# A change to a kernel

A Trainium2 kernel in raw Bass. Each change is traced through the code before it is run; then its result is given, and at the end why.

## The inputs

From the reference program:

~~~python
D_MODEL = 1024
BATCH = 1
SEQ = 256
DEPTH = 2
D_MIX = D_MODEL
S5_WIDTH = D_MIX // 2
S5_GROUP_CH = 16
S5_GROUPS = S5_WIDTH // S5_GROUP_CH
S5_STATE = 64
S5_CHUNK = 128
GLA_WIDTH = D_MIX - S5_WIDTH
GLA_HEADS = 4
GLA_DK = GLA_WIDTH // 2
GLA_HEAD_K = GLA_DK // GLA_HEADS
GLA_HEAD_V = GLA_WIDTH // GLA_HEADS
GLA_GATE_RANK = 16
GLA_GATE_TAU = 16.0
GLA_CHUNK = 64
IN_SPLITS = (S5_WIDTH, S5_WIDTH + GLA_DK, S5_WIDTH + 2 * GLA_DK, S5_WIDTH + 2 * GLA_DK + GLA_WIDTH, S5_WIDTH + 2 * GLA_DK + 2 * GLA_WIDTH)
IN_COLS = S5_WIDTH + 2 * GLA_DK + 2 * GLA_WIDTH + GLA_GATE_RANK
D_FF = 7 * D_MODEL // 2
N_EXPERTS = 8
TOP_K = 2
N_DENSE = (DEPTH + 1) // 2
N_MOE = DEPTH // 2
DN_ALPHA = (2.0 * DEPTH) ** 0.25
DN_BETA = (8.0 * DEPTH) ** -0.25
N_MOD = 6
MOD_STD = 0.1
LN_EPS = 1e-5
RMS_EPS = 1e-6
CHUNK = 64
Q_BLOCK = 128
N_MEM = 256
EPS = 1e-6
DA_HEADS = 4
DA_DIM = 64
DA_VDIM = 2 * DA_DIM
SB_HEADS = 4
SB_DIM = 64
MLA_HEADS = 4
MLA_NOPE = 64
MLA_ROPE = 32
MLA_V = 64
def setup_inputs(seed=0):
    out = dict(first_inputs(seed))
    for name, value in second_inputs(seed + 1).items():
        if name != "x":
            out[name + "_2"] = value
    return out
def setup_inputs(seed=0):
    import zlib
    import numpy as np
    out = dict(_drawn_inputs(seed))
    spreads = {}
    factors = {'mod_b': 2.893,
     's5_lam_re': 64.0,
     's5_lam_im': 40.216,
     's5_log_dt': 4.942,
     's5_b_re': 25.698,
     's5_b_im': 45.076,
     's5_c_re': 8.0,
     's5_c_im': 20.488,
     's5_b_glu': 8.0,
     'gla_b_alpha': 8.0,
     'gla_head_gain': 4.893,
     'moe_b_router': 3.514,
     'mix_norm_g_2': 3.693,
     'da_q_norm_g_2': 8.0,
     'da_k_norm_g_2': 8.0,
     'da_lambda_2': 2.681,
     'da_subln_g_2': 8.0,
     'sb_out_g_2': 8.0,
     'mla_cq_norm_g_2': 8.0,
     'mla_ckv_norm_g_2': 6.389,
     'mla_q_norm_g_2': 8.0,
     'mla_k_norm_g_2': 8.0,
     'mla_out_g_2': 8.0,
     'memx_norm_g_2': 8.0,
     'mem_norm_g_2': 8.0,
     'mem_q_norm_g_2': 8.0,
     'mem_k_norm_g_2': 8.0,
     'ffn_norm_g_2': 3.627}
    for name, (base, spread) in spreads.items():
        noise = np.random.default_rng([zlib.crc32(name.encode()), seed]).standard_normal(out[name].shape)
        drawn = base * np.exp(spread * noise) if base else spread * noise
        out[name] = jnp.asarray(drawn.astype(out[name].dtype))
    for name, factor in factors.items():
        out[name] = (out[name] * factor).astype(out[name].dtype)
    return out
~~~

## The kernel

This version passes the check below. Parts that the changes do not touch are left out, as marked.

~~~python
import math
import numpy as np
import concourse.bass as bass
from concourse import mybir
from contextlib import ExitStack
F32 = mybir.dt.float32
F32R = mybir.dt.float32r
ALU = mybir.AluOpType
ACT = mybir.ActivationFunctionType
AX = mybir.AxisListType
ADD, SUB, MUL, MAX, MIN = ALU.add, ALU.subtract, ALU.mult, ALU.max, ALU.min
D, F, L = 1024, 3584, 2
# ... lines 13 to 17 left out
NCV, CV = 4, 1024
AR_N = 14848
# ... lines 20 to 80 left out
    def then_inc(self, signal, step=None):
        assert self.told is None, (signal.name, step)
        dry = self.eng.e is None
        self.told = (signal, signal.count(step, dry))
        if not dry:
            self.raw.then_inc(signal.sem, signal.by)
        return self
class Engine:
# ... lines 89 to 96 left out
    def wait_ge(self, signal, count, step=None):
        if self.e is not None:
            self.wait(signal, signal.value(count, step))
# ... lines 100 to 128 left out
    def tt(self, o, a, b, op):
        return self.did(lambda: self.e.tensor_tensor(o, a, b, op))
    def ts(self, o, a, s1, s2, op0, op1=None):
        if s2 is None:
            return self.did(lambda: self.e.tensor_scalar(o, a, s1, None, op0))
        return self.did(lambda: self.e.tensor_scalar(o, a, s1, s2, op0, op1))
    def stt(self, o, a, s, b, op0, op1):
        return self.did(lambda: self.e.scalar_tensor_tensor(out=o, in0=a, scalar=s, in1=b, op0=op0, op1=op1))
    def red(self, o, a, op):
        return self.did(lambda: self.e.tensor_reduce(out=o, in_=a, op=op, axis=AX.X))
    def cp(self, o, a):
        return self.did(lambda: self.e.tensor_copy(o, a))
    def rcp(self, o, a):
        return self.did(lambda: self.e.reciprocal(o, a))
# ... lines 143 to 146 left out
    def top8(self, o, a):
        return self.did(lambda: self.e.max(o, a))
    def act(self, o, a, f, bias=0.0, scale=1.0, acc=None):
        if acc is None:
            return self.did(lambda: self.e.activation(o, a, f, bias=bias, scale=scale))
        return self.did(lambda: self.e.activation(o, a, f, bias=bias, scale=scale, accum_out=acc))
# ... lines 153 to 164 left out
        self.dst, self.src, self.slot, self.use = dst, src, slot, use
        self.parts, self.raw, self.before = [], None, None
class Part:
    def __init__(self, i, load, src, hi, lo, kk, k0, last):
        self.i, self.load, self.src, self.hi, self.lo, self.kk, self.k0, self.last = i, load, src, hi, lo, kk, k0, last
        self.prev, self.both, self.los = None, None, 0
class Weights:
# ... lines 172 to 180 left out
        self.loads, self.parts, self.of, self.raws = [], [], {}, {}
    def plan(self, key, src, kt, n, raw=None, ring=NCV, both=False):
# ... lines 183 to 185 left out
        for g in range(0, kt, kg):
# ... lines 187 to 199 left out
            kk = min(kn, CV // n)
# ... lines 201 to 223 left out
    def fetch(self, sp, loads):
        for ld in loads:
            if ld.before is not None:
                if ld.before.raw is not None:
                    sp.wait_ge(*ld.before.raw)
                else:
                    sp.wait_ge(self.lo, ld.before.parts[-1].los)
# ... lines 231 to 240 left out
    def los(self, v, n):
        for p in self.parts[self.next_lo:self.next_lo + n]:
            if p.both is not None:
                v.wait_ge(self.hi, p.i + 2)
                v.tt(p.both[2], p.both[0], p.both[1].bitcast(F32), SUB).then_inc(self.lo)
            elif p.i == 0 or p.los != self.parts[p.i - 1].los:
                v.wait_ge(self.hi, p.i + 1)
                v.tt(p.lo, p.src, p.hi.bitcast(F32), SUB).then_inc(self.lo)
        self.next_lo += n
def run(strand, pieces=None):
    if pieces is None:
        for _ in strand:
            pass
    else:
        for _ in range(pieces):
            next(strand, None)
# ... lines 257 to 287 left out
def build(nc, w):
    ctx = ExitStack()
    with ctx:
# ... lines 291 to 297 left out
        X = sb("X", 2048)[:, :].rearrange("p (t n) -> p t n", t=2)
# ... lines 299 to 301 left out
        with nc.sbuf_tensor("HF", [128, 4096], F32) as HF:
            pass
        HTR = sbr("HTR", 4096).rearrange("p (z n) -> p z n", z=2)
        with nc.sbuf_tensor("WF", [128, 2 * NCV * CV], F32) as WF:
            pass
        WH, WL = sbr("WH", NCV * CV), sbr("WL", NCV * CV)
        with nc.sbuf_tensor("MOD", [128, 6144], F32) as MOD:
# ... lines 309 to 317 left out
        with nc.sbuf_tensor("AR", [128, AR_N], F32) as AR:
# ... lines 319 to 323 left out
        SMALL = sb("SMALL", 720)
        FLAG = ctx.enter_context(nc.sbuf_tensor("FLAG", [128, 1], mybir.dt.int32))[:, :]
        PS = ctx.enter_context(nc.psum_tensor("PS", [128, 8, 512], F32))
# ... lines 327 to 330 left out
        COL = SMALL[:, 0:8]
        def bk(b):
            return PS[:, b, :]
        def sm(a, n):
            return SMALL[:, a:a + n]
# ... lines 336 to 346 left out
        CW = SMALL[:, 256:272].rearrange("p (e t) -> p e t", t=2)
        RK = SMALL[:, 304:320].rearrange("p (e t) -> p e t", t=2)
        SEL = SMALL[:, 320:336].rearrange("p (t e) -> p t e", t=2)
# ... lines 350 to 358 left out
        W = Weights(signal, "", RG, PAIRS)
# ... lines 360 to 366 left out
        def plan_moe(P):
            todo = [(e, n) for e in range(NE) for n in range(7)]
            for j in range(len(todo) + 1):
                if j < len(todo):
                    e, n = todo[j]
                    cs = slice(n * 512, (n + 1) * 512)
# ... lines 373 to 547 left out
        def v_h_mod(v, r, l, isc):
# ... lines 549 to 555 left out
            def low(q):
                v.wait_ge(hm_a, r, f"h{q}")
                v.tt(HT8[1][:, 2 * q:2 * q + 2, :], H[:, q % 2, 0:512].rearrange("p (k n) -> p k n", k=2),
                     HT8[0][:, 2 * q:2 * q + 2, :].bitcast(F32), SUB).then_inc(hm_v, f"l{q}")
# ... lines 560 to 568 left out
        def pe_project(pe, key, cols, first, ready, between=lambda j: None):
            ready(2)
            for j in range((cols + 511) // 512):
# ... lines 572 to 574 left out
                for p in W.of[(*key, j)]:
# ... lines 576 to 580 left out
                    for t in range(2):
                        for k in range(p.kk):
                            kk = p.k0 + k
# ... lines 584 to 588 left out
        def a_project(a, key, cols, PR, ahead, between=lambda j: None, scale=1.0, ready=lambda: None):
            for j in range((cols + 511) // 512):
                nb = min(512, cols - j * 512)
                parts = W.of[(*key, j)]
# ... lines 593 to 596 left out
                a.wait_ge(W.used, parts[-1].i + 1)
# ... lines 598 to 600 left out
        def v_project(v, key, cols, PR, ahead, between=lambda j: None, scale=1.0):
            for j in range((cols + 511) // 512):
                nb = min(512, cols - j * 512)
                parts = W.of[(*key, j)]
# ... lines 605 to 608 left out
                v.wait_ge(W.used, parts[-1].i + 1)
# ... lines 610 to 631 left out
        KE = WF[:, 1536:3072].rearrange("p (l n) -> p l n", l=NLEV)
# ... lines 633 to 646 left out
        def pe_gla(pe, l):
# ... lines 648 to 678 left out
            for c in range(2):
                def scores(i):
# ... lines 681 to 684 left out
                    for lev in range(7):
                        o = PS[:, 1, lev * 128:(lev + 1) * 128] if lev < 4 else PS[:, 2, (lev - 4) * 128:(lev - 3) * 128]
                        kk = KE[p0:p0 + 64, lev, tok(t)] if lev < 6 else kT[p0:p0 + 64, c, tok(t)]
# ... lines 688 to 725 left out
        def v_gla(v, l):
# ... lines 727 to 754 left out
            v.tt(T3, B3[:, :, 63:64].broadcast_to([128, 8, 64]), B3, SUB).then_inc(gla_v, "kd")
# ... lines 756 to 775 left out
            for c in range(2):
                def level(lev):
# ... lines 778 to 781 left out
                    v.tt(T4[:, :, 1, :], B4[:, :, 1, :], ref, SUB).then_inc(gla_v, f"lev{c}{lev}")
# ... lines 783 to 801 left out
                for i in range(4):
# ... lines 803 to 812 left out
                    v.red(SR[:, i % 2], SMX.rearrange("p (l i) -> p i l", l=7), ADD).then_inc(gla_v, f"SR{c}{i}")
# ... lines 814 to 825 left out
        def a_gla(a, l):
# ... lines 827 to 836 left out
            a.act(tA, bT, ACT.Exp).then_inc(gla_a, "eb")
            yield
            a.wait_ge(gla_v, l, "kd")
            a.act(tA, tA, ACT.Exp).then_inc(gla_a, "ekd")
            a.act(sm(48, 8), bT.rearrange("p c (m s) -> p (c m) s", s=64)[:, :, 63], ACT.Exp).then_inc(gla_a, "ebl")
            for c in range(2):
                for lev in range(NLEV):
# ... lines 844 to 848 left out
                    a.act(tB[:, lev % 2], tA[:, lev % 2], ACT.Exp).then_inc(gla_a, f"e{c}{lev}")
# ... lines 850 to 971 left out
        def a_s5_rows(a):
            yield
            a.wait_ge(s5_lam_in, 3)
            a.act(LDT, LDT, ACT.Exp).then_inc(sw_a, "dt")
# ... lines 976 to 1097 left out
        def pe_s5(pe, l):
# ... lines 1099 to 1120 left out
            for q in range(4):
# ... lines 1122 to 1129 left out
                x.then_inc(s5_pe, f"P{q}")
            for q in range(4):
# ... lines 1132 to 1141 left out
                pe.wait_ge(s5_v if q % 2 else s5_a, l, f"P{q}")
# ... lines 1143 to 1147 left out
        def v_s5(v, l):
# ... lines 1149 to 1171 left out
            v.tt(G1, G1, G3, SUB).then_inc(s5_v, "Hr")
# ... lines 1173 to 1175 left out
            for q in (1, 3):
                yield
                v.wait_ge(s5_pe, l, f"P{q}")
                v.cp(PO[q // 2][:, 1].rearrange("p s j h -> p j s h"), PS[0:63, 4 + q, :].rearrange("p (j s h) -> p j s h", j=4, s=4)).then_inc(s5_v, f"P{q}")
# ... lines 1180 to 1191 left out
        def a_s5(a, l):
# ... lines 1193 to 1203 left out
            for q in (0, 2):
                yield
                a.wait_ge(s5_pe, l, f"P{q}")
                a.act(PO[q // 2][:, 0].rearrange("p s j h -> p j s h"),
                      PS[0:63, 4 + q, :].rearrange("p (j s h) -> p j s h", j=4, s=4), ACT.Copy).then_inc(s5_a, f"P{q}")
# ... lines 1209 to 1235 left out
        def nothing(*_):
# ... lines 1237 to 1272 left out
        def pe_glu(pe, l):
# ... lines 1274 to 1280 left out
            for p in W.of["glu", l]:
# ... lines 1282 to 1284 left out
                for o in range(4):
                    for k in range(p.kk):
                        kk = p.k0 + k
# ... lines 1288 to 1294 left out
            for h in range(2):
                for p in W.of["w_out", l, h]:
# ... lines 1297 to 1300 left out
                    for t in range(2):
                        for k in range(p.kk):
                            kk = p.k0 + k
# ... lines 1304 to 1306 left out
        def v_glu(v, l):
            yield
            v.wait_ge(glu_a, l, "y")
            v.stt(yT[1], Y2, 0.5, yT[0].bitcast(F32), MUL, SUB).then_inc(glu_v, "y")
            for i, k0 in enumerate((0, 2)):
                yield
                v.wait_ge(glu_a, l, f"g{k0}")
                v.tt(gE[1][:, k0:k0 + 2, :], pair(i), gE[0][:, k0:k0 + 2, :].bitcast(F32), SUB).then_inc(glu_v, f"g{k0}")
# ... lines 1315 to 1344 left out
        def pe_matmul_out(pe, key, src, kt):
            for h in range(2):
                for p in W.of[(*key, h)]:
                    pe.wait_ge(W.lo, p.los)
                    for t in range(2):
                        for k in range(p.kk):
                            kk = p.k0 + k
# ... lines 1352 to 1357 left out
        def v_post_ln(v, r, gt, parts, acc=None):
            for h in range(2):
                c = slice(h * 512, (h + 1) * 512)
                if acc is None:
                    yield
                    v.wait_ge(W.used, parts[h].i + 1)
# ... lines 1364 to 1386 left out
        def v_ln_rest(v, r, to):
            v.wait_ge(ln_in, 2 * r + 2)
            for t in range(2):
# ... lines 1390 to 1392 left out
                if t:
                    x.then_inc(ln_v, "rest")
# ... lines 1395 to 1412 left out
        def a_ln_rows(a, l, name, after):
            if after is not None:
                a.wait_ge(ln_v, after, "rest")
# ... lines 1416 to 1423 left out
        def pe_out(pe, l):
            def x():
                yield from pe_glu(pe, l)
                def ready():
                    if l == 0:
                        pe.wait_ge(sw_v, 1, "jobK3")
                    else:
                        pe.wait_ge(rt_v, 0, "bias")
# ... lines 1432 to 1464 left out
        SG = AR[:, 2048:3072].rearrange("p (t n) -> p t n", t=2)
        AC = AR[:, 3072:4096].rearrange("p (t n) -> p t n", t=2)
        AT = [ATR[:, z * 1024:(z + 1) * 1024].rearrange("p (k n) -> p k n", k=4) for z in range(2)]
        ffn_pe, ffn_v, ffn_a = signal("ffn_pe"), signal("ffn_v"), signal("ffn_a")
        def pe_up(pe, parts, b0, ready, mid=None):
            for j, p in enumerate(parts):
                if j == 2 and mid is not None:
                    mid()
                pe.wait_ge(W.lo, p.los)
                for t in range(2):
                    for k in range(p.kk):
                        kk = p.k0 + k
                        ready(kk)
                        x = pe.mm3(PS[:, b0 + 2 * t, :], HT8[0][:, kk, tok(t)], HT8[1][:, kk, tok(t)], p.h3[:, k, :],
                                   p.l3[:, k, :], kk == 0, kk == 7)
                x.then_inc(W.used)
        def pe_down(pe, parts, r, first, last):
            for p in parts:
                pe.wait_ge(W.lo, p.los)
                i = p.k0
                for t in range(2):
                    pe.wait_ge(ffn_v, r, f"lo{t}")
                    for h in range(2):
                        c = slice(h * 512, (h + 1) * 512)
                        x = pe.mm3(PS[:, t * 2 + h, :], AT[0][:, i, tok(t)], AT[1][:, i, tok(t)], p.h3[:, 0, c], p.l3[:, 0, c],
                                   first and i == 0, last and i == 3)
                x.then_inc(W.used)
        def pe_ffn(pe, gate, up, down, nblk, r0, ready, sums=None):
            for n in range(nblk):
# ... lines 1494 to 1497 left out
                beside = n == sums
                pe_up(pe, W.of[gate(n)], 4, ready,
                      (lambda: pe_sums(pe, lambda: pe.wait_ge(ffn_v, r - 1, "lo0"))) if beside else None)
                if beside:
# ... lines 1502 to 1505 left out
                if up is not None:
                    pe_up(pe, W.of[up(n)], 5, ready)
# ... lines 1508 to 1515 left out
        def v_ffn(v, up, down, nblk, r0, between=nothing, beside=nothing):
            for n in range(nblk):
# ... lines 1518 to 1520 left out
                beside(n)
                if up is not None:
                    W.los(v, 4)
                for t in range(2):
# ... lines 1525 to 1527 left out
                    if up is None:
                        v.tt(AC[:, t], SG[:, t], SG[:, t], MUL).then_inc(ffn_v, f"ac{t}")
                    else:
                        v.wait_ge(W.used, W.of[up(n)][-1].i + 1)
# ... lines 1532 to 1534 left out
                for t in range(2):
                    v.wait_ge(ffn_a, r, f"hi{t}")
                    v.tt(AT[1][:, :, tok(t)], PS[:, 5 + 2 * t, :].rearrange("p (k n) -> p k n", k=4),
                         AT[0][:, :, tok(t)].bitcast(F32), SUB).then_inc(ffn_v, f"lo{t}")
            W.los(v, 4)
        def a_ffn(a, gate, up, down, nblk, r0, scale=lambda t: 1.0, ready=lambda: None, beside=nothing):
            for n in range(nblk):
                r = r0 + n
                W.his(a, 4)
                beside(n)
                a.wait_ge(W.used, W.of[gate(n)][-1].i + 1)
                ready()
                for t in range(2):
                    if n:
                        a.wait_ge(ffn_v, r - 1, f"ac{t}")
                    a.act(SG[:, t], PS[:, 4 + 2 * t, :], ACT.Relu if up is None else ACT.Silu,
                          scale=scale(t)).then_inc(ffn_a, f"sg{t}")
                if up is not None:
# ... lines 1553 to 1561 left out
        RW = AR[:, 14720:14784].rearrange("p (k e) -> p k e", k=8)
        RWR = [ATR[:, z * 64:(z + 1) * 64].rearrange("p (k e) -> p k e", k=8) for z in range(2)]
        RB = AR[:, 14784:14792]
# ... lines 1565 to 1567 left out
        rt_pe, rt_v, rt_a = signal("router_pe"), signal("router_v"), signal("router_a")
        bias_out, tb_in = signal("bias_out", by=16), signal("bias_tiles_in", by=16)
        flag_v = signal("flag_v")
        def a_second_in(a):
# ... lines 1572 to 1580 left out
            a.dma(RB, rowb(w["moe_b_router"][0, :])).then_inc(rt_in)
# ... lines 1582 to 1586 left out
        def v_second_in(v):
# ... lines 1588 to 1593 left out
            v.cp(BIAS, PS[0:8, 5, 0:384]).then_inc(rt_v, "bias")
            yield
            v.wait_ge(rt_a, 0, "rw")
            v.tt(RWR[1], RW, RWR[0].bitcast(F32), SUB).then_inc(rt_v, "rw")
        def a_second_out(a):
            yield
            a.wait_ge(rt_in, 2)
            a.act(RWR[0], RW, ACT.Copy).then_inc(rt_a, "rw")
            yield
            a.wait_ge(rt_v, 0, "bias")
            a.dma(scratch, BIAS).then_inc(bias_out)
        def pe_router(pe):
            pe.wait_ge(rt_v, 0, "rw")
            for t in range(2):
                for k in range(8):
                    x = pe.mm3(PS[:, t, 0:8], HT8[0][:, k, tok(t)], HT8[1][:, k, tok(t)], RWR[0][:, k, :], RWR[1][:, k, :],
                               k == 0, k == 7)
                x.then_inc(rt_pe, f"logits{t}")
            pe.wait_ge(rt_v, 0, "chosen")
            pe.mm(PS[:, 2, 0:8], UP, SEL[:, 0, :], True, True)
            pe.mm(PS[:, 2, 8:16], ONE, SEL[:, 0, :], True, False)
# ... lines 1615 to 1658 stand in the diff
        EAT = [ATR[:, z * 1024:(z + 1) * 1024].rearrange("p (u k n) -> p u k n", u=2, k=4) for z in range(2)]
        HE = [HTR[:, z, :].rearrange("p (u k n) -> p u k n", u=2, k=8) for z in range(2)]
        PP = AR[:, 4096:4608].rearrange("p (u t n) -> p u t n", u=2, t=2)
        GM = AR[:, 4608:5632].rearrange("p (g k n) -> p g k n", g=2, k=4)
        PT = PTR.rearrange("p (u n) -> p u n", u=2)
        DE = [DER[:, z * 1024:(z + 1) * 1024] for z in range(2)]
        moe_pe, moe_v, moe_a = signal("moe_pe"), signal("moe_v"), signal("moe_a")
        over_pe, over_v, over_a = signal("over_moe_pe"), signal("over_moe_v"), signal("over_moe_a")
        def pe_moe(pe, P, s_pe, s_v, s_a):
            def gather(e):
                u = e % 2
                pe.wait_ge(s_v, e, "pp")
                for g in range(2):
                    if e:
                        pe.wait_ge(s_a, e - 1, f"gm{g}")
                        if e > 1:
                            pe.wait_ge(s_v, e - 2, f"acc1{g}")
                        if g == 0:
                            pe.wait_ge(s_a, e - 1, "pt")
                    for k in range(4):
                        for t in range(2):
                            x = pe.mm(PS[:, 2 + g, k * 128:(k + 1) * 128], X[:, t, (g * 4 + k) * 128:(g * 4 + k + 1) * 128],
                                      PP[:, u, t], t == 0, t == 1)
                    x.then_inc(s_pe, f"ga{g}")
            def put_back(e):
                u = e % 2
                pe.wait_ge(s_a, e, "gm0")
# ... lines 1686 to 1696 stand in the diff
            def scatter(e):
                u = e % 2
                pe.wait_ge(s_a, e, "pt")
                for t in range(2):
                    for h in range(2):
                        c = slice(h * 512, (h + 1) * 512)
                        pe.wait_ge(s_v, e, f"de{h}")
                        if t:
                            pe.wait_ge(s_v, e, f"acc0{h}")
                        elif e:
                            pe.wait_ge(s_v, e - 1, f"acc1{h}")
                        pe.mm(PS[:, 2 + h, :], PT[:, u, tok(t)], DE[0][:, c], True, False)
                        pe.mm(PS[:, 2 + h, :], PT[:, u, tok(t)], DE[1][:, c], False, True).then_inc(s_pe, f"sc{t}{h}")
            def down(j):
                e, n = todo[j]
                for p in P.of["moe_down", e, n]:
                    pe.wait_ge(P.lo, p.los)
                    pe.wait_ge(s_v, j, "at")
                    if n == 0 and e:
                        for h in range(2):
                            pe.wait_ge(s_v, e - 1, f"de{h}")
                    i = p.k0
                    for h in range(2):
                        c = slice(h * 512, (h + 1) * 512)
                        x = pe.mm3(PS[:, h, :], EAT[0][:, j % 2, i, :], EAT[1][:, j % 2, i, :], p.h3[:, 0, c], p.l3[:, 0, c],
                                   n == 0 and i == 0, n == 6 and i == 3)
                    x.then_inc(P.used)
            gather(0)
# ... lines 1725 to 1736 stand in the diff
                if n == 3 and e + 1 < NE:
                    gather(e + 1)
                if n == 4 and e + 1 < NE:
                    put_back(e + 1)
                if n == 1 and e:
                    scatter(e - 1)
                if j:
                    down(j - 1)
                pe.wait_ge(s_v, j, "ac")
                for i in range(4):
                    x = pe.tr(PS[:, 4 + 2 * u, i * 128:(i + 1) * 128], EAC[:, u, i * 128:(i + 1) * 128], IDN)
# ... lines 1748 to 1754 stand in the diff
                if e > 1:
                    v.wait_ge(s_pe, e - 2, "pb")
                for t in range(2):
                    x = v.ts(PP[:, u, t], slots, RK[:, e, t:t + 1], None, ALU.is_equal)
                x.then_inc(s_v, "pp")
            def gather(e):
                u = e % 2
                for g in range(2):
                    v.wait_ge(s_a, e, f"he{g}")
                    v.tt(HE[1][:, u, g * 4:g * 4 + 4, :], GM[:, g], HE[0][:, u, g * 4:g * 4 + 4, :].bitcast(F32),
                         SUB).then_inc(s_v, f"he{g}")
            def scatter(e):
                for t in range(2):
                    for h in range(2):
                        c = slice(h * 512, (h + 1) * 512)
                        v.wait_ge(s_pe, e, f"sc{t}{h}")
                        v.stt(ACC[:, t, c], PS[:, 2 + h, :], CW[:, e, t:t + 1], ACC[:, t, c], MUL, ADD).then_inc(
                            s_v, f"acc{t}{h}")
            def results(e):
                for h in range(2):
                    c = slice(h * 512, (h + 1) * 512)
# ... lines 1776 to 1781 stand in the diff
                P.los(v, 8 if j else 4)
                v.wait_ge(s_a, j, "sg")
                v.wait_ge(P.used, P.of["moe_up", e, n][-1].i + 1)
                if j >= 2:
                    v.wait_ge(s_pe, j - 2, "at")
                v.tt(EAC[:, u], ESG[:, u], PS[:, 5 + 2 * u, :], MUL).then_inc(s_v, "ac")
                if n == 1 and e:
                    scatter(e - 1)
                P.los(v, 4)
                beside(e, n)
                if n == 0 and e:
# ... lines 1793 to 1797 left out
                v.wait_ge(s_a, j, "at")
                v.tt(EAT[1][:, u], four(4 + 2 * u), EAT[0][:, u].bitcast(F32), SUB).then_inc(s_v, "at")
            results(NE - 1)
            scatter(NE - 1)
        def a_moe(a, P, s_pe, s_v, s_a, beside=nothing):
            def gather(e):
                u = e % 2
                for g in range(2):
                    a.wait_ge(s_pe, e, f"ga{g}")
                    if e:
                        a.wait_ge(s_v, e - 1, f"he{g}")
                    for k in range(4):
                        c = 48 + 32 + g * 4 + k
# ... lines 1811 to 1817 stand in the diff
            def put_back(e):
                a.wait_ge(s_pe, e, "pb")
                if e > 1:
                    a.wait_ge(s_pe, e - 2, "sc11")
                a.act(PT[:, e % 2], PS[:, 2, 0:256], ACT.Copy).then_inc(s_a, "pt")
            def results(e):
                a.wait_ge(P.used, P.of["moe_down", e, 6][-1].i + 1)
                if e:
                    a.wait_ge(s_pe, e - 1, "sc11")
                for h in range(2):
                    a.act(DE[0][:, h * 512:(h + 1) * 512], PS[:, h, :], ACT.Copy).then_inc(s_a, f"de{h}")
            gather(0)
            put_back(0)
            for j, (e, n) in enumerate(todo):
                u = j % 2
                P.his(a, 4)
                a.wait_ge(P.used, P.of["moe_gate", e, n][-1].i + 1)
                if j >= 2:
                    a.wait_ge(s_v, j - 2, "ac")
                a.act(ESG[:, u], PS[:, 4 + 2 * u, :], ACT.Silu).then_inc(s_a, "sg")
                if j:
                    P.his(a, 4)
# ... lines 1840 to 1843 left out
                P.his(a, 4)
                beside(e, n)
                if n == 0 and e:
                    results(e - 1)
                if j >= 2:
                    a.wait_ge(P.used, P.of[("moe_down", *todo[j - 2])][-1].i + 1)
                a.wait_ge(s_pe, j, "at")
                a.act(EAT[0][:, u], four(4 + 2 * u), ACT.Copy).then_inc(s_a, "at")
            results(NE - 1)
        moe_ends = [0]
        def overflow(eng, key, program):
# ... lines 1855 to 1871 left out
            if eng.e is None:
# ... lines 1873 to 1882 left out
        PR2 = two(AR[:, 0:5440])
        ET = AR[:, 5440:7488].rearrange("p (m n) -> p m n", m=8)
        AM = AR[:, 7488:8512].rearrange("p (m n) -> p m n", m=4)
        AT2 = AR[:, 8512:9536].rearrange("p (u n) -> p u n", u=4)
        SCR_ALL = two(AR[:, 12800:14848])
# ... lines 1888 to 1916 left out
        def v_norm(v, r, gain, banks=(4, 5, 6, 7)):
            for i, k0 in enumerate(range(0, 8, 2)):
                v.wait_ge(nt_a, r, f"nh{i}")
                for k in range(2):
                    x = v.stt(HT8[1][:, k0 + k, :], PS[:, banks[i], k * 256:(k + 1) * 256], gain[:, k0 + k:k0 + k + 1],
                              HT8[0][:, k0 + k, :].bitcast(F32), MUL, SUB)
# ... lines 1923 to 1955 left out
        def pe_attend(pe, r, s_pe, s_v, s_a, qf, kf, wdt_of, v_of, sb_, tb, ob, E, A_T):
            for t in range(2):
                wdt = wdt_of(t)
                for i, m in enumerate(ORDER):
                    if t and i % 2 == 0:
                        yield
                        pe.wait_ge(s_a, r, f"c{t - 1}3")
                        pe.wait_ge(s_v, r, f"c{t - 1}2")
                        pe.wait_ge(s_a, r, f"ex{t - 1}3")
                    x = pe.mm(PS[:, sb_[i // 2], (i % 2) * wdt:(i % 2 + 1) * wdt], qf(m, t), kf(m, wdt), True, True)
                    x.then_inc(s_pe, f"s{t}{i}")
                for i in range(4):
                    yield
                    pe.wait_ge(s_a, r, f"ex{t}3" if sb_ == tb else f"ex{t}{i}")
                    if i >= 2:
                        pe.wait_ge(s_a if i % 2 else s_v, r, f"c{t}{i - 2}")
                    elif t and sb_ != tb:
                        pe.wait_ge(s_a if i % 2 else s_v, r, f"c{t - 1}{i + 2}")
                    for k in range(wdt // 128):
                        x = pe.tr(PS[:, tb[i % 2], k * 128:(k + 1) * 128], E[:, i, k * 128:(k + 1) * 128], IDN)
                    x.then_inc(s_pe, f"tr{t}{i}")
                    if i == 0 and t:
                        yield
                        pe.wait_ge(s_v, r, "o0")
                    if i:
                        yield
                        pv(pe, r, s_pe, s_v, s_a, t, i - 1, wdt, v_of, ob, A_T)
                yield
                pv(pe, r, s_pe, s_v, s_a, t, 3, wdt, v_of, ob, A_T)
        def pv(pe, r, s_pe, s_v, s_a, t, i, wdt, v_of, ob, A_T):
            pe.wait_ge(s_a if i % 2 else s_v, r, f"c{t}{i}")
# ... lines 1987 to 1989 left out
            x.then_inc(s_pe, f"pv{t}{i}")
        def v_attend(v, r, s_pe, s_v, s_a, st, wdt_of, hcol, mask, sb_, tb, ob, A_T, scale=None):
            mx, su = sm(st, 4), sm(st + 16, 4)
            for t in range(2):
                wdt = wdt_of(t)
                for b in range(2):
                    vw = PS[:, sb_[b], 0:2 * wdt].rearrange("p (m n) -> p m n", m=2)
                    yield
                    v.wait_ge(s_pe, r, f"s{t}{2 * b + 1}")
                    if mask:
                        v.ms(PS[0:64, sb_[b], 0:2 * wdt].rearrange("p (m n) -> p m n", m=2)[:, :, wdt - 64:wdt], NEG)
                    v.red(mx[:, 2 * b:2 * b + 2], vw, MAX)
# ... lines 2002 to 2006 left out
                x.then_inc(s_v, f"mx{t}")
                yield
                v.wait_ge(s_a, r, f"ex{t}3")
                v.rcp(su, su)
                for i in (0, 2):
                    yield
                    v.wait_ge(s_pe, r, f"tr{t}{i}")
                    if t:
                        v.wait_ge(s_pe, r, f"pv0{i}")
                    v.cp(A_T[:, i, 0:wdt], PS[:, tb[0], 0:wdt]).then_inc(s_v, f"c{t}{i}")
                yield
                v.wait_ge(s_pe, r, f"pv{t}3")
# ... lines 2019 to 2021 left out
        def a_attend(a, r, s_pe, s_v, s_a, st, wdt_of, sb_, tb, E, A_T, scale=None):
            mx, su = sm(st, 4), sm(st + 16, 4)
            for t in range(2):
                wdt = wdt_of(t)
                yield
                a.wait_ge(s_v, r, f"mx{t}")
                if t:
                    a.wait_ge(s_pe, r, "tr03")
                    a.wait_ge(s_v, r, "o0")
                for i in range(4):
                    a.act(E[:, i, 0:wdt], PS[:, sb_[i // 2], (i % 2) * wdt:(i % 2 + 1) * wdt], ACT.Exp, bias=mx[:, i:i + 1],
                          scale=1.0 if scale is None else sm(scale + 4 * t + ORDER[i], 1),
                          acc=su[:, i:i + 1]).then_inc(s_a, f"ex{t}{i}")
                for i in (1, 3):
                    yield
                    a.wait_ge(s_pe, r, f"tr{t}{i}")
                    if t:
                        a.wait_ge(s_pe, r, f"pv0{i}")
                    a.act(A_T[:, i, 0:wdt], PS[:, tb[1], 0:wdt], ACT.Copy).then_inc(s_a, f"c{t}{i}")
# ... lines 2041 to 2045 left out
        DST, D_AT = 64, 0
        lam_init = [0.8 - 0.6 * math.exp(-0.3 * l) for l in range(L)]
        def pe_diff(pe, l):
# ... lines 2049 to 2057 left out
            for t in range(2):
                wdt = 128 * (t + 1)
                per = 2 if t else 4
                for z in range(2):
# ... lines 2062 to 2066 left out
                    elif z:
                        yield
                        pe.wait_ge(da_a, l, f"ex{t}0")
# ... lines 2070 to 2097 left out
        def v_diff(v, l):
# ... lines 2099 to 2103 left out
            v.red(LAM, lsc, ADD).then_inc(da_v, "lam")
# ... lines 2105 to 2123 left out
            for t in range(2):
                wdt = 128 * (t + 1)
                per = 2 if t else 4
                for z in range(2):
                    mx = sm(DST + 4 * z, 4)
# ... lines 2129 to 2134 left out
                    v.ts(mx, mx, -1.0, None, MUL).then_inc(da_v, f"mx{t}{z}")
                s1, s2, r1 = sm(DST + 16, 4), sm(DST + 20, 4), sm(DST + 24, 4)
                yield
                v.wait_ge(da_a, l, f"ex{t}1")
# ... lines 2139 to 2161 left out
        def a_diff(a, l):
# ... lines 2163 to 2167 left out
            a.act(LAM, LAM, ACT.Exp).then_inc(da_a, "lam")
# ... lines 2169 to 2176 left out
            for t in range(2):
                wdt = 128 * (t + 1)
                per = 2 if t else 4
                for z in range(2):
                    yield
                    a.wait_ge(da_v, l, f"mx{t}{z}")
# ... lines 2183 to 2188 left out
                    x.then_inc(da_a, f"ex{t}{z}")
# ... lines 2190 to 2280 left out
        Z, LG, CS, SAT = (WF[:, 1024 * i:1024 * i + 1024].rearrange("p (m n) -> p m n", m=4) for i in range(2, 6))
# ... lines 2282 to 2327 left out
        def v_stick(v, l):
# ... lines 2329 to 2337 left out
            for t in range(2):
                wdt = 128 * (t + 1)
                zz, lg, cs = Z[:, :, 0:wdt], LG[:, :, 0:wdt], CS[:, :, 0:wdt]
# ... lines 2341 to 2349 left out
                v.tt(cs, cs, zz, ADD).then_inc(sb_v, f"e{t}")
# ... lines 2351 to 2366 left out
        def a_stick(a, l):
            for t in range(2):
                wdt = 128 * (t + 1)
                lg = LG[:, :, 0:wdt]
# ... lines 2371 to 2381 left out
                a.act(lg, lg, ACT.Ln, bias=1.0).then_inc(sb_a, f"l{t}")
                yield
                a.wait_ge(sb_v, l, f"e{t}")
                a.act(CS[:, :, 0:wdt], CS[:, :, 0:wdt], ACT.Exp).then_inc(sb_a, f"e{t}")
# ... lines 2386 to 2497 left out
        def a_latent(a, l):
# ... lines 2499 to 2509 left out
            a.act(LSC, AR[:, 12608:14144], ACT.Square).then_inc(la_a, "sq")
# ... lines 2511 to 2523 left out
        def v_heads(v, r, nb, dst, banks):
            for i, k0 in enumerate(range(0, nb, 2)):
                v.wait_ge(cat_a, r, f"h{nb}{k0}")
                v.tt(dst[1][:, k0:k0 + 2, :], pair(banks[i]), dst[0][:, k0:k0 + 2, :].bitcast(F32), SUB).then_inc(cat_v, f"l{nb}{k0}")
# ... lines 2528 to 2531 left out
        def v_add(v, parts):
            for h in range(2):
                v.wait_ge(W.used, parts[h].i + 1)
# ... lines 2535 to 2545 left out
        def pe_memory(pe, l):
            for p in W.of["mem_q", l]:
                pe.wait_ge(W.lo, p.los)
                for t in range(2):
                    for k in range(p.kk):
                        kk = p.k0 + k
                        pe.wait_ge(nt_v, 3 * l + 1, f"nl{kk // 2}")
# ... lines 2553 to 2602 left out
        def v_beside(v, n, rest):
            if n in (1, 2):
                run(rest, 2)
# ... lines 2606 to 2617 left out
        def ffn1():
            return (lambda n: ("gate", n)), (lambda n: ("up", n)), (lambda n: ("down", n))
# ... lines 2620 to 2645 left out
        def v_w_in(v, l):
            yield from v_h_mod(v, 2 * l, l, 1)
            rest = v_ln_rest(v, 1, X) if l else None
            yield from v_project(v, ("w_in", l), INC1, PR1, AHEAD1, (lambda j: run(rest, 1)) if l else (lambda j: None))
# ... lines 2650 to 2680 left out
        def pe_program(pe):
            pe.wait_ge(consts_in, 1)
            weave(pe, "start", p=pe_first(pe), r=pe_s5_first(pe))
            for l in range(L):
                if l:
                    run(pe_w_in(pe, 1))
# ... lines 2687 to 2693 left out
                else:
                    pe_router(pe)
                    pe_moe(pe, W, moe_pe, moe_v, moe_a)
                    overflow(pe, "pe", lambda: pe_moe(pe, OW, over_pe, over_v, over_a))
            pe.fence(ends)
            for l in range(L):
                pe.fence(ends)
                pe_norm(pe, 3 * l, lambda i: pe.wait_ge(add_v, 3 * l - 1, f"x{i // 2}") if l else None)
                run(pe_project(pe, ("w_in2", l), INC2, FIRST[2 + l], lambda k: pe.wait_ge(nt_v, 3 * l, f"nl{k // 2}")))
# ... lines 2703 to 2714 left out
        def v_program(v):
            v.ms(COL[:, 0:1], math.pi / 2)
            v.ms(COL[:, 1:2], 1.0)
            v.wait_ge(c_in, 1)
            v.ts(sm(16, 8), CB[:, 0:8], -80.0, None, MAX, None).then_inc(silu_v, "clamped")
            v.wait_ge(silu_a, 1)
            v.ts(sm(16, 8), sm(16, 8), 1.0, None, ADD)
            v.rcp(sm(16, 8), sm(16, 8))
# ... lines 2723 to 2729 left out
            for l in range(L):
                if l:
                    run(v_w_in(v, 1))
                v.fence(ends)
                v_mixers(v, l)
                v.fence(ends)
                v_out(v, l)
                v.fence(ends)
                if l == 0:
                    v_sums_clear(v)
                    s5w, rest = v_s5_out(v, 1), v_ln_rest(v, 0, X)
                    v_ffn(v, *ffn1()[1:], 7, 0, lambda: run(s5w, 1), lambda n: v_beside(v, n, rest))
                    run(v_post_ln(v, 1, GTF, [W.of["down", 6][-1]] * 2))
# ... lines 2743 to 2749 stand in the diff
            v.fence(ends)
            for l in range(L):
                v.fence(ends)
                v_norm(v, 3 * l, gcol(0, l))
                run(v_project(v, ("w_in2", l), INC2, PR2, AHEAD2, scale=rstd(1)))
                v.fence(ends)
                weave(v, f"attention{l}", b=v_stick(v, l), c=v_latent(v, l), d=v_diff(v, l), k=v_keys(v, l))
                v.fence(ends)
                W.los(v, 4)
                v_heads(v, l, 8, HT8, (4, 5, 6, 7))
                W.los(v, 8)
                v_add(v, [W.of["w_out2", l, h][-1] for h in range(2)])
# ... lines 2762 to 2767 left out
        def a_program(a):
            a.dma(KC[:, :], w["consts"]).then_inc(consts_in)
            a.wait_ge(silu_v, 0, "clamped")
            a.act(sm(16, 8), sm(16, 8), ACT.Exp, scale=-1.0).then_inc(silu_a)
# ... lines 2772 to 2777 left out
            for l in range(L):
                if l:
                    run(a_w_in(a, 1))
# ... lines 2781 to 2785 left out
                if l == 0:
                    a_ffn(a, *ffn1(), 7, 0, beside=lambda n: a_beside(a, n))
                else:
                    a_router(a)
                    a_moe(a, W, moe_pe, moe_v, moe_a, lambda e, n: a_ln_rows(a, 1, "ffn", 2) if (e, n) == (4, 5) else None)
                    overflow(a, "a", lambda: (OW.his(a, 4), a_moe(a, OW, over_pe, over_v, over_a)))
                    W.his(a, 4)
                run(a_post_ln(a, 2 * l + 1))
# ... lines 2794 to 2796 left out
            for l in range(L):
# ... lines 2798 to 2800 left out
                run(a_project(a, ("w_in2", l), INC2, PR2, AHEAD2, scale=rstd(0), ready=lambda: a.wait_ge(nt_v, 3 * l, "rs")))
# ... lines 2802 to 2848 left out
        assert W.next_hi >= len(W.parts) and W.next_lo >= len(W.parts)
# ... lines 2850 to 2888 left out
~~~

## The check

Each version is built for the chip and then run in the instruction-level simulator with its race detector on. The run must end, and the outputs must be finite and agree with the reference within bounds. A version can fail by a data race, a semaphore race, a deadlock, NaN or inf, wrong values, a read of memory that it has not written, or a refusal by the build. The simulator fills memory that was never written with NaN and refuses most reads of bytes that still belong to an earlier tile.

## Change 1, to the kernel above

~~~diff
--- before.py
+++ after.py
@@ -1615,44 +1615,46 @@
             pe.mm(PS[:, 2, 8:16], UP, SEL[:, 1, :], False, True)
             pe.mm(PS[:, 2, 16:24], ONE, SEL[:, 0, :], True, False)
             pe.mm(PS[:, 2, 16:24], ONE, SEL[:, 1, :], False, True).then_inc(rt_pe, "ranks")
+        RT_EX = AR[:, 8576:8594].rearrange("p (t n) -> p t n", t=2)
         def v_router(v):
             one8 = COL[:, 1:2].broadcast_to([128, 8])
-            lg, mx, gt_, eq, cs, ex = (AR[:, 8528 + i * 8:8536 + i * 8] for i in range(6))
+            gt_, eq, cs = (AR[:, 8528 + i * 8:8536 + i * 8] for i in range(3))
+            lg, mx = ([AR[:, 8600 + 16 * i + 8 * t:8608 + 16 * i + 8 * t] for t in range(2)] for i in range(2))
             for t in range(2):
                 v.wait_ge(rt_pe, 0, f"logits{t}")
-                v.tt(lg, PS[:, t, 0:8], RB, ADD)
-                v.top8(mx, lg)
-                v.ts(gt_, lg, mx[:, 1:2], None, ALU.is_gt)
-                v.ts(eq, lg, mx[:, 1:2], None, ALU.is_equal)
+                v.tt(lg[t], PS[:, t, 0:8], RB, ADD)
+                v.top8(mx[t], lg[t])
+                v.ts(gt_, lg[t], mx[t][:, 1:2], None, ALU.is_gt)
+                v.ts(eq, lg[t], mx[t][:, 1:2], None, ALU.is_equal)
                 v.scan(cs, one8, eq)
                 v.red(sm(280, 1), gt_, ADD)
                 v.ts(cs, cs, sm(280, 1), 2.0, ADD, ALU.is_le)
                 v.tt(eq, eq, cs, MUL)
-                v.tt(gt_, gt_, eq, ADD)
-                v.ts(ex, lg, mx[:, 0:1], None, SUB)
-                v.tt(sm(281, 1), mx[:, 1:2], mx[:, 0:1], SUB).then_inc(rt_v, f"less{t}")
-                v.wait_ge(rt_a, 0, f"exp{t}")
-                v.ts(sm(281, 1), sm(281, 1), 1.0, None, ADD)
-                v.rcp(sm(281, 1), sm(281, 1))
-                x = v.tt(SEL[:, t, :], gt_, one8, MUL)
-                if t:
-                    x.then_inc(rt_v, "chosen")
-                v.tt(gt_, gt_, ex, MUL)
-                v.ts(CW[:, :, t], gt_, sm(281, 1), None, MUL)
+                x = v.tt(SEL[:, t, :], gt_, eq, ADD)
+            x.then_inc(rt_v, "chosen")
+            for t in range(2):
+                v.ts(RT_EX[:, t, 0:8], lg[t], mx[t][:, 0:1], None, SUB)
+                x = v.tt(RT_EX[:, t, 8:9], mx[t][:, 1:2], mx[t][:, 0:1], SUB)
+            x.then_inc(rt_v, "less")
             v.wait_ge(rt_pe, 0, "ranks")
             for t in range(2):
                 v.ts(RK[:, :, t], PS[:, 2, t * 8:t * 8 + 8], 1.0, None, ADD)
                 v.tt(RK[:, :, t], RK[:, :, t], SEL[:, t, :], MUL)
                 v.ts(RK[:, :, t], RK[:, :, t], -1.0, None, ADD)
+        def v_shares(v):
             v.red(sm(282, 1), PS[:, 2, 16:24], MAX)
             v.ts(FLAG, sm(282, 1), 128.0, None, ALU.is_gt).then_inc(flag_v)
             v.ms(ACC, 0.0)
+            v.wait_ge(rt_a, 0, "exp")
+            for t in range(2):
+                v.ts(sm(280, 1), RT_EX[:, t, 8:9], 1.0, None, ADD)
+                v.rcp(sm(280, 1), sm(280, 1))
+                v.tt(RT_EX[:, t, 0:8], RT_EX[:, t, 0:8], SEL[:, t, :], MUL)
+                v.ts(CW[:, :, t], RT_EX[:, t, 0:8], sm(280, 1), None, MUL)
         def a_router(a):
-            ex = AR[:, 8568:8576]
-            for t in range(2):
-                a.wait_ge(rt_v, 0, f"less{t}")
-                a.act(ex, ex, ACT.Exp)
-                a.act(sm(281, 1), sm(281, 1), ACT.Exp).then_inc(rt_a, f"exp{t}")
+            a.act(AR[:, 8595:8596], COL[:, 1:2], ACT.Exp)
+            a.wait_ge(rt_v, 0, "less")
+            a.act(RT_EX, RT_EX, ACT.Exp).then_inc(rt_a, "exp")
         todo = [(e, n) for e in range(NE) for n in range(7)]
         ESG = AR[:, 2048:3072].rearrange("p (u n) -> p u n", u=2)
         EAC = AR[:, 3072:4096].rearrange("p (u n) -> p u n", u=2)
@@ -1686,11 +1688,13 @@
                 for t in range(2):
                     x = pe.tr(PS[:, 2, tok(t)], PP[:, u, t], IDN)
                 x.then_inc(s_pe, "pb")
-            def up(parts, b, u):
+            def up(parts, b, u, begun=None):
                 for p in parts:
                     pe.wait_ge(P.lo, p.los)
                     for k in range(p.kk):
                         kk = p.k0 + k
+                        if begun is not None and kk % 4 == 0:
+                            pe.wait_ge(s_v, begun, f"he{kk // 4}")
                         x = pe.mm3(PS[:, b, :], HE[0][:, u, kk, :], HE[1][:, u, kk, :], p.h3[:, k, :], p.l3[:, k, :], kk == 0,
                                    kk == 7)
                     x.then_inc(P.used)
@@ -1725,12 +1729,9 @@
             put_back(0)
             for j, (e, n) in enumerate(todo):
                 u = j % 2
-                if n == 0:
-                    for g in range(2):
-                        pe.wait_ge(s_v, e, f"he{g}")
                 if j >= 2:
                     pe.wait_ge(s_v, j - 2, "at")
-                up(P.of["moe_gate", e, n], 4 + 2 * u, e % 2)
+                up(P.of["moe_gate", e, n], 4 + 2 * u, e % 2, e if n == 0 else None)
                 if j >= 2:
                     pe.wait_ge(s_v, j - 2, "ac")
                 up(P.of["moe_up", e, n], 5 + 2 * u, e % 2)
@@ -1748,7 +1749,7 @@
                 x.then_inc(s_pe, "at")
             down(len(todo) - 1)
             scatter(NE - 1)
-        def v_moe(v, P, s_pe, s_v, s_a, part, beside=nothing):
+        def v_moe(v, P, s_pe, s_v, s_a, part, beside=nothing, first=nothing):
             slots = KC[:, K_IOTA + 128 * part:K_IOTA + 128 * part + 128]
             def choose(e):
                 u = e % 2
@@ -1776,6 +1777,7 @@
                     v.wait_ge(s_a, e, f"de{h}")
                     v.tt(DE[1][:, c], PS[:, h, :], DE[0][:, c].bitcast(F32), SUB).then_inc(s_v, f"de{h}")
             choose(0)
+            first()
             gather(0)
             for j, (e, n) in enumerate(todo):
                 u = j % 2
@@ -1811,7 +1813,6 @@
                         x = a.act(GM[:, g, k, :], PS[:, 2 + g, k * 128:(k + 1) * 128], ACT.Identity, scale=MC[:, c:c + 1],
                                   bias=MC[:, c - 8:c - 7])
                     x.then_inc(s_a, f"gm{g}")
-                for g in range(2):
                     if e >= 2:
                         a.wait_ge(P.used, P.of["moe_up", e - 2, 6][-1].i + 1)
                     a.act(HE[0][:, u, g * 4:g * 4 + 4, :], GM[:, g], ACT.Copy).then_inc(s_a, f"he{g}")
@@ -2743,7 +2744,8 @@
                 else:
                     v_router(v)
                     rest = v_ln_rest(v, 2, H)
-                    v_moe(v, W, moe_pe, moe_v, moe_a, 0, lambda e, n: run(rest, 1) if n == 5 else None)
+                    v_moe(v, W, moe_pe, moe_v, moe_a, 0, lambda e, n: run(rest, 1) if n == 5 else None,
+                          lambda: v_shares(v))
                     overflow(v, "v", lambda: (OW.los(v, 4), v_moe(v, OW, over_pe, over_v, over_a, 1)))
                     W.los(v, 4)
                     run(v_post_ln(v, 3, GTF, None, ACC))
~~~

### Trace

1. The diff, hunk by hunk.
- `v_router`: `lg` and `mx` become per-t tiles at AR 8600..8631. `gt_`, `eq`, `cs` stay at 8528..8551. `RT_EX` is AR 8576..8593 viewed as [128, 2, 9]. "chosen" is told once after both t; "less0"/"less1" become "less".
- `v_shares` is new: it reads PS bank 2 columns 16:24, writes FLAG, clears ACC, waits for "exp", and writes CW.
- `a_router`: a one-column Exp into AR 8595, then one Exp over `RT_EX`, told as "exp".
- `up` in `pe_moe`: a `begun` argument, with waits for "he0"/"he1" at kk 0 and 4.
- PE main loop: the two "he" waits at n == 0 leave, and `begun` is passed to the gate call.
- `v_moe`: a `first` argument, called between `choose(0)` and `gather(0)`.
- `a_moe.gather`: the second `for g` line goes, so the HE[0] copy follows each GM half.
- `v_program`: `v_shares` is passed as `first` for the main pass only.

2. Addresses. `gt_`, `eq`, `cs` take 8528..8551; `RT_EX` takes 18 columns, 8576..8593; the dummy takes 8595. `lg[0]` is 8600..8607, `lg[1]` 8608..8615, `mx[0]` 8616..8623, `mx[1]` 8624..8631. None overlap, and all lie below AR_N = 14848. The named MoE tiles PP and GM end at 5632, and RW starts at 14720. The definitions of ACC, DER and PTR are left out, so whether one of them covers 8576..8631 cannot be told from the print. No finding.

3. Values of the shares. For each t, `RT_EX[:, t, 0:8]` receives lg minus the largest, and `RT_EX[:, t, 8:9]` the second minus the first. All 18 columns are written before the Exp reads them. The share is then exp(lg-m0) * SEL / (1 + exp(m1-m0)), as before. SEL was `gt_ + eq` times one, and is now `gt_ + eq` directly: the same number. Arithmetic closes.

4. Handshake of the router. VectorE tells "chosen" on the SEL write of t = 1, and the SEL write of t = 0 precedes it on that strict FIFO queue. PE waits for "chosen" after both logits groups, which VectorE also waits for one at a time. ACT waits for "less" and tells "exp"; VectorE waits for "exp" in `v_shares`. Could VectorE wait there for ACT while ACT waits for VectorE? ACT's only wait in `a_router` is "less", told before `v_shares` begins. No cycle. How `did` orders dependent instructions on one engine is left out.

5. The dummy `a.act(AR[:, 8595:8596], COL[:, 1:2], ACT.Exp)`. COL 1 is written by `v.ms(COL[:, 1:2], 1.0)` at the start of `v_program`, ahead of the instruction that tells "clamped". ACT waits for "clamped" early in `a_program`, so the column is written before the read. Exp of 1 is finite and column 8595 lies outside `RT_EX`. The ACT fences ahead of `a_router` fall in omitted lines, so the order against earlier users of that column is not settled by the print.

6. The moved lines `v.red(sm(282, 1), PS[:, 2, 16:24], MAX)` and the FLAG compare. PE writes those columns with the four "ranks" matmuls. VectorE waits for "ranks" in `v_router`, so the value is present by then. Who writes bank 2 next, and what holds that writer back? The next PE program is `pe_moe`, which calls `gather(0)` after its definitions. For e = 0 the lines are `pe.wait_ge(s_v, e, "pp")` and then, the `if e:` block being skipped, `pe.mm(PS[:, 2 + g, k * 128:(k + 1) * 128], ...)`. With g = 0 and k = 0 that is bank 2 columns 0:128, which contains 16:24. The only thing PE waits for is "pp" of e = 0.

7. Where "pp" stands against the moved read. In `v_moe` the order is now `choose(0)`, `first()`, `gather(0)`. `choose(0)` ends in `x.then_inc(s_v, "pp")`, and `first()` is `v_shares(v)`, whose first instruction is the reduction over PS bank 2. So "pp" is raised by an instruction ahead of the read, and it says nothing about the read. Before the change the reduction stood at the end of `v_router`, ahead of `choose(0)`, so "pp" covered it.

8. Could another signal cover it? PE's waits between "ranks" and the first gather matmul are "pp" alone in the printed lines. `flag_v` is told by the FLAG compare after the reduction, but `gather(0)` contains no wait for it. "exp" is told by ACT to VectorE and does not reach PE. ACT tells nothing that PE waits for before `gm0`, which comes after the matmuls. The read of columns 16:24 and the write of columns 0:128 are therefore unordered. The two engines may also meet in one bank on the same quadrants: the Trainium skill's PSUM page says a TensorE write and a VectorE read in one bank × quadrant at once raise an error, and colliding reads return wrong data. If the matmul wins, the maximum is taken over gathered activations and the overflow flag can be wrong.

9. The other moved lines of `v_shares`. The ACC clear and the CW writes precede VectorE's `scatter(0)`, reached at e = 1, n = 1 on the same queue. CW and RK are separate SMALL columns. RK is still computed before `choose(0)` reads it and before "pp". These close.

10. The PE "he" waits. Gate parts with n = 512 have kk = min(kn, 1024 // 512), at most 2, so kk runs 0..7 and waits fall at 0 and 4. HE[0] and HE[1] columns 0..3 need "he0" from VectorE, and 4..7 need "he1". VectorE's `he{g}` follows its own wait for ACT's `he{g}`, so both halves are covered. For n > 0 or for the up matrix the gate at n = 0 has already passed both. Closes for e = 0, 3 and 7 alike.

11. ACT's merged gather. With g = 0 it waits for ga0 (and, if e > 0, he0 of e - 1), writes GM half 0, tells gm0, copies HE[0] half 0 and tells he0, then goes on to g = 1. For e ≥ 2 the wait for the last moe_up part of e - 2 now stands ahead of GM half 1. PE finishes that part before it reaches `gather(e)`, issued at n == 3 of e - 1, so no cycle forms. PE's `gather(0)` needs only "pp", and VectorE's `gather(0)` follows "exp", which ACT tells before `a_moe`. No deadlock.

12. Weighing. The handshakes, shares and split "he" waits hold in the printed lines; the scratch columns cannot be checked against ACC, whose address is omitted. The fault met first, on every schedule for a detector that judges ordering, is VectorE's reduction of PS bank 2 columns 16:24 after "pp", against PE's `gather(0)` writing bank 2 on "pp" alone. A wrong flag value would only be a consequence. The forecast is a data race.

Verdict before the run: it fails with a data race (chance of passing: 4 in 100).

### Result

The version failed with a data race.

~~~text
PsumBankConflict: PSUM bank conflict (core 0): PE WRITE(PS) and the earlier DVE READ(PS) both use PSUM bank 2, partitions 0-31, and nothing orders them: the earlier instruction is DVE instruction #873 and engine PE is only synchronized with DVE instructions through #872.
Prior Instruction I-19230 : DVE TensorReduce wait:S[moe_v]>=1 out=[dt.float32@SMALL_set+282:[[720, 128], [1, 1]]] in=[dt.float32@PS_set+1040:[[4096, 128], [1, 8]]] op=AluOpType.max axis=AxisListType.X  update:S[own_v]++1
Current Instruction I-3346 :  PE Matmult wait:S[moe_v]>=1 out=[dt.float32@PS_set+1024:[[4096, 128], [1, 128]]] in=[dt.float32@AR_set+4096:[[14848, 128], [1, 128]], dt.float32@X_set:[[2048, 128], [1, 128]]] start_tensor_calc=True stop_tensor_calc=False tile_size=(128, 128) tile_position=(0, 0) 
~~~

## Trying a fix

Steps 6 to 8 found it: DVE #873 is the moved TensorReduce at PS+1040, bank 2 column 16; PE's Matmult at PS+1024, `moe_v`>=1, covers only #872, "pp". The reduction must precede "pp"; only that line moves.

~~~diff
--- before.py
+++ after.py
@@ -1642,6 +1642,6 @@
                 v.tt(RK[:, :, t], RK[:, :, t], SEL[:, t, :], MUL)
                 v.ts(RK[:, :, t], RK[:, :, t], -1.0, None, ADD)
+            v.red(sm(282, 1), PS[:, 2, 16:24], MAX)
         def v_shares(v):
-            v.red(sm(282, 1), PS[:, 2, 16:24], MAX)
             v.ts(FLAG, sm(282, 1), 128.0, None, ALU.is_gt).then_inc(flag_v)
             v.ms(ACC, 0.0)
~~~

The reduction now follows the "ranks" wait and stands before `choose(0)`, so "pp" covers VectorE's last read of bank 2 before `gather(0)`. The flag compare, ACC clear and shares touch no PSUM and stay behind "pp". No signal count or space changes. The risk left is what the first fault may have hidden: scratch columns 8576 to 8631, or the dummy Exp at 8595, against left-out users of AR. That risk seems modest. Chance of passing: 85 in 100.

The patched version passed the check.

The run confirms that the reduction before "pp" cures the race in the simulator; the patched version was not run on a chip. The patch adds no wait. It gives up only the deferral of that one reduction past `choose(0)`, while the flag compare, the ACC clear and the shares stay in `v_shares`. That ACC lies outside PSUM, as the forecast has it, rests on a definition left out. The try says that the reduction must precede "pp", which is too strict: PE could instead wait for `flag_v` before `gather(0)`, since the compare that tells it uses the result of the reduction. That would put a further wait ahead of `gather(0)` and was not run.

## Why change 1 failed

A release signal raised by a compute instruction covers what its engine computed up to that instruction, and nothing issued later. In `v_moe`, `choose(0)` raises "pp" and only then does `first()` issue the reduction, so PE's wait for "pp" left its first gather matmul unordered with that read of bank 2. Before the change the reduction stood at the end of `v_router`, ahead of `choose(0)`, so "pp" covered it.

On a chip, the Trainium skill's PSUM page makes such an overlap an error that spoils the read.

The trace in hindsight. The forecast was right, for the right cause. Steps 6 to 8 decided it, and the patched version bears them out. Two details of the trace are false, and neither bears on the verdict. Step 1 says that `gt_`, `eq` and `cs` stay at 8528..8551, but they move there from 8544..8567. Step 6 says that four "ranks" matmuls write columns 16:24, but the printed group has five matmuls and only the last two write those columns.

Step 2 left open whether an unprinted tile covers columns 8576..8631 of AR, and step 5 whether earlier users of column 8595 were ordered. The patched version keeps both choices and passes, so neither led to a reported fault in that run. Step 4 left same-engine ordering to the unprinted `did`, and step 10 used `kn`, whose line is left out. The wrong flag in step 8 follows from the same pair and leaves with the repair.

To carry over. When a read is moved later on its engine, find the next writer on another engine of what it reads, in PSUM the next access to its bank, a read included, and the signal that releases that access. For a compute read, check that it comes no later than the instruction that raises that signal and that this instruction is compute too, or that another wait or an explicit drain orders that access after the read.
